# A change to a kernel

A Trainium2 kernel in Tile for eight cores. Each change is traced through the code before it is run; then its result is given, and at the end why.

## The inputs

From the reference program:

~~~python
D_MODEL = 2048
BATCH = 1
SEQ = 256
DEPTH = 1
MLA_HEADS = 16
MLA_QK_DIM = 128
MLA_V_DIM = 128
MLA_Q_RANK = 512
MLA_KV_RANK = 256
IDX_HEADS = 16
IDX_DIM = 64
IDX_TOPK_MAX = 256
Q_BLOCK = 128
GLA_HEADS = 4
GLA_KEY_DIM = D_MODEL // 2
GLA_VAL_DIM = D_MODEL
GLA_GATE_RANK = 16
GLA_GATE_TAU = 16.0
GLA_CHUNK = 64
FFN_HIDDEN = -(-8 * D_MODEL // (3 * 256)) * 256
N_MIXERS = 2
DEEPNORM_ALPHA = (2 * DEPTH) ** 0.25
DEEPNORM_BETA = (8 * DEPTH) ** -0.25
NORM_EPS = 1e-5
kernel_name = "hybrid_dsa_gla_deepnorm"
_drawn_inputs = setup_float32
def setup_float32(seed: int = 0) -> dict:
    key = jax.random.key(0)
    ks = iter(jax.random.split(key, 64))
    def nrm(shape, scale):
        return jax.random.normal(next(ks), shape, jnp.float32) * scale
    def gain(n):
        return 1.0 + nrm((n,), 0.02)
    D, F = D_MODEL, FFN_HIDDEN
    beta = DEEPNORM_BETA
    inp = {"x": nrm((BATCH, SEQ, D), 1.0)}
    inp["l0_w_in"] = nrm((D, MLA_Q_RANK + MLA_KV_RANK + IDX_DIM + IDX_HEADS), D ** -0.5)
    inp["l0_q_norm"] = gain(MLA_Q_RANK)
    inp["l0_kv_norm"] = gain(MLA_KV_RANK)
    inp["l0_w_uq"] = nrm((MLA_Q_RANK, MLA_HEADS * MLA_QK_DIM), MLA_Q_RANK ** -0.5)
    inp["l0_w_qidx"] = nrm((MLA_Q_RANK, IDX_HEADS * IDX_DIM), MLA_Q_RANK ** -0.5)
    inp["l0_w_uk"] = nrm((MLA_HEADS, MLA_QK_DIM, MLA_KV_RANK), MLA_KV_RANK ** -0.5)
    inp["l0_w_uv"] = nrm((MLA_HEADS, MLA_KV_RANK, MLA_V_DIM), MLA_KV_RANK ** -0.5)
    inp["l0_w_out"] = nrm((MLA_HEADS * MLA_V_DIM, D), beta * (MLA_HEADS * MLA_V_DIM) ** -0.5)
    inp["l0_ln1_g"] = gain(D)
    inp["l0_ln1_b"] = nrm((D,), 0.02)
    inp["l0_ffn_gate"] = nrm((D, F), D ** -0.5)
    inp["l0_ffn_up"] = nrm((D, F), D ** -0.5)
    inp["l0_ffn_down"] = nrm((F, D), beta * F ** -0.5)
    inp["l0_ln2_g"] = gain(D)
    inp["l0_ln2_b"] = nrm((D,), 0.02)
    inp["l1_w_in"] = nrm((D, 2 * GLA_KEY_DIM + 2 * GLA_VAL_DIM + GLA_GATE_RANK), D ** -0.5)
    inp["l1_w_gk_up"] = nrm((GLA_GATE_RANK, GLA_KEY_DIM), GLA_GATE_RANK ** -0.5)
    inp["l1_b_gk"] = nrm((GLA_KEY_DIM,), 0.1)
    inp["l1_head_norm"] = gain(GLA_VAL_DIM // GLA_HEADS)
    inp["l1_w_out"] = nrm((GLA_VAL_DIM, D), beta * GLA_VAL_DIM ** -0.5)
    inp["l1_ln1_g"] = gain(D)
    inp["l1_ln1_b"] = nrm((D,), 0.02)
    inp["l1_ffn_gate"] = nrm((D, F), D ** -0.5)
    inp["l1_ffn_up"] = nrm((D, F), D ** -0.5)
    inp["l1_ffn_down"] = nrm((F, D), beta * F ** -0.5)
    inp["l1_ln2_g"] = gain(D)
    inp["l1_ln2_b"] = nrm((D,), 0.02)
    return inp
def setup_float32(seed=0):
    import zlib
    import numpy as np
    out = dict(_drawn_inputs(seed))
    spreads = {}
    factors = {'l0_q_norm': 5.219,
     'l0_kv_norm': 8.0,
     'l0_ln1_g': 2.674,
     'l0_ln1_b': 2.734,
     'l0_ln2_g': 2.791,
     'l0_ln2_b': 2.75}
    for name, (base, spread) in spreads.items():
        noise = np.random.default_rng([zlib.crc32(name.encode()), seed]).standard_normal(out[name].shape)
        drawn = base * np.exp(spread * noise) if base else spread * noise
        out[name] = __import__('jax').numpy.asarray(drawn.astype(out[name].dtype))
    for name, factor in factors.items():
        out[name] = (out[name] * factor).astype(out[name].dtype)
    return out
def setup_inputs():
    return {k: jnp.asarray(v).astype(jnp.bfloat16) for k, v in setup_float32(0).items()}
~~~

## The kernel

This version passes the check below.

~~~python
from contextlib import ExitStack
import concourse.bass as bass
import concourse.masks as masks
from concourse import mybir
BF = mybir.dt.bfloat16
F32 = mybir.dt.float32
I32 = mybir.dt.int32
ACT = mybir.ActivationFunctionType
ALU = mybir.AluOpType
AX = mybir.AxisListType
ENG = mybir.EngineType
ALL = ("core_a", "core_b", "hbm")
EPS = 1e-5
ALPHA = 2.0 ** 0.25
NEG = -1.0e30
P = 106
def input_shard_spec():
    return {
        "l0_w_in": (None, ALL),
        "l0_w_uq": (None, ALL),
        "l0_w_uk": (ALL, None, None),
        "l0_w_uv": (ALL, None, None),
        "l0_w_out": (None, ALL),
        "l0_ffn_gate": (None, ALL),
        "l0_ffn_up": (None, ALL),
        "l0_ffn_down": (ALL, None),
    }
def kernel(tc, ins, outs):
    nc = tc.nc
    V, S, T, GP = nc.vector, nc.scalar, nc.tensor, nc.gpsimd
    out = outs[0]
    pid_v = nc.vector.partition_id()
    pid_s = nc.sync.partition_id()
    with ExitStack() as es:
        pool = es.enter_context(tc.sbuf_pool(name="sb", bufs=1))
        pp = es.enter_context(tc.psum_pool(name="ps", bufs=4))
        es_a = ExitStack()
        pool_a = es_a.enter_context(tc.sbuf_pool(name="sba", bufs=1))
        def sb(shape, dt, name):
            return pool.tile(shape, dt, name=name)
        def sa(shape, dt, name):
            return pool_a.tile(shape, dt, name=name)
        def bank(name, dt=F32):
            return pp.tile([128, 512 if dt == F32 else 1024], dt, name=name, tag="bank")
        def hold(name):
            return pp.tile([128, 512], F32, name=name, tag="hold", bufs=4)
        ld = nc.sync.dma_start
        OWN = sb([P, 8, 64], BF, "OWN")
        G = sb([P, 8, 512], BF, "G")
        GS = sb([128, 8, 4], F32, "GS")
        MK = sb([128, 4, 128], BF, "MK")
        O = {g: sb([128, 8, 2, n], BF, f"O{g}") for g, n in (("E", 64), ("A", 64), ("B", 128))}
        RG = {g: sb([128, 8, 2, n], BF, f"RG{g}") for g, n in (("E", 66), ("A", 64), ("B", 128))}
        SR = [sb([128, 8, 2], F32, f"SR{a}") for a in range(2)]
        RES = [sb([128, 256], BF, f"RES{a}") for a in range(2)]
        Y = [sb([128, 8, 256], BF, f"Y{a}") for a in range(2)]
        OU = [sb([128, 8, 256], BF, f"OU{a}") for a in range(2)]
        shared = [OWN, G, GS, MK] + list(O.values()) + list(RG.values()) + SR + RES + Y + OU
        cc = es.enter_context(
            tc.collective(
                replica_groups=[list(range(8))],
                shared_outs=[t[:] if t is not RG["E"] else t[:, :, :, 0:64] for t in shared],
                sems=len(shared) + 3,
            )
        )
        sems = list(cc.sems)
        es.enter_context(tc.manual_schedule(engines={ENG.PE, ENG.Pool, ENG.DVE, ENG.Activation, ENG.SP}))
        def bcast(dst, src, **kw):
            sem = sems.pop(0)
            inc = cc.remote_dma_broadcast_einops(dst, src, remote_sem=sem, **kw)
            cc.wait_inc(sem, inc, acquire=[dst])
        x_sb = sa([128, 2, 2, 1024], BF, "x_sb")
        xr = ins["x"][0].rearrange("(a p) d -> p a d", p=128)
        xh = ins["x"][0].rearrange("(a p) (h d) -> p a h d", p=128, h=2)
        wi = sa([128, 2, 8, P], BF, "wi")
        wir = ins["l0_w_in"].rearrange("(h p j) c -> p h j c", p=128, h=2)
        ld(out=x_sb[:, 0, 0], in_=xh[:, 0, 0])
        ld(out=wi[:, 0], in_=wir[:, 0])
        ld(out=x_sb[:, 0, 1], in_=xh[:, 0, 1])
        ld(out=wi[:, 1], in_=wir[:, 1])
        ld(out=x_sb[:, 1, 0], in_=xh[:, 1, 0])
        ld(out=x_sb[:, 1, 1], in_=xh[:, 1, 1])
        idb = sb([128, 128], BF, "idb")
        masks.make_identity(nc, idb[:])
        idf = sb([128, 128], F32, "idf")
        masks.make_identity(nc, idf[:])
        pi = sa([64, 4], I32, "pi")
        GP.iota(pi[:, 0:1], pattern=[[0, 1]], base=0, channel_multiplier=1)
        ui = sa([64, 240], I32, "ui")
        GP.iota(ui[:], pattern=[[1, 240]], base=-112, channel_multiplier=0)
        cm = sa([64, 64], BF, "cm")
        masks.make_causal_mask(nc, cm[:], mask_val=NEG)
        epsv = sb([128, 1], F32, "epsv")
        V.memset(epsv[:], EPS)
        dum = sb([128, 1], F32, "dum")
        rows = sa([1, 3, 848], BF, "rows")
        nc.scalar.dma_start(out=rows[:, 0, 0:512], in_=ins["l0_q_norm"].rearrange("(o n) -> o n", o=1))
        nc.scalar.dma_start(out=rows[:, 0, 512:768], in_=ins["l0_kv_norm"].rearrange("(o n) -> o n", o=1))
        S.activation(dum[:], epsv[:], ACT.Sqrt)
        junk = sb([128, 512], BF, "junk")
        V.memset(junk[:], 0.25)
        ones_b = sb([128, 1], BF, "ones_b")
        V.memset(ones_b[:], 1.0)
        V.memset(rows[:, 0, 768:848], 1.0)
        V.memset(rows[:, 1:3], 0.0)
        V.memset(rows[:, 1, 0:512], 1.0 / 512)
        V.memset(rows[:, 2, 512:768], 1.0 / 256)
        wq = sa([P, 5, 1024], BF, "wq")
        GP.memset(wq[64:P, 4, :], 0.0)
        wukn = sa([128, 2, 424], BF, "wukn")
        GP.memset(wukn[:], 0.0)
        wuq = sa([P, 5, 256], BF, "wuq")
        GP.memset(wuq[64:P, 4, :], 0.0)
        wuv = sa([P, 4, 2, 128], BF, "wuv")
        GP.memset(wuv[:, 0], 0.0)
        GP.memset(wuv[:, 3], 0.0)
        ld(out=wq[:, 0:4], in_=ins["l0_w_qidx"][0:424].rearrange("(r p) c -> p r c", p=P))
        ld(out=wq[0:88, 4], in_=ins["l0_w_qidx"][424:512])
        ld(out=wukn[:, :, 88:344], in_=ins["l0_w_uk"].rearrange("h d r -> d h r"))
        def warm(n, w=512):
            wp = bank("warm")
            for _ in range(n):
                T.matmul(wp[:, 0:w], junk[:, 0:128], junk[:, 0:w], start=True, stop=True)
        ones_f = sb([128, 128], F32, "ones_f")
        GP.memset(ones_f[:], 1.0)
        bdh = sa([128, 8, 64], BF, "bdh")
        bdl = sa([128, 8, 64], BF, "bdl")
        GP.memset(bdh[:], 0.0)
        GP.memset(bdl[:], 0.0)
        tm = sa([64, 65], F32, "tm")
        GP.memset(tm[:, 64:65], -1.0e29)
        warm(5)
        xT = sa([128, 2, 8, 256], BF, "xT")
        xv = x_sb[:].rearrange("p a h (q j) -> p a h j q", j=8)
        pj = [hold("pj0"), hold("pj1")]
        gcol = sa([P, 1], F32, "gcol")
        flg = sa([P, 2], BF, "flg")
        pay_o = sa([P, 8, 2, 2, 16], BF, "pay_o")
        pay = sa([P, 2, 256], BF, "pay")
        sq = sa([P, 256], BF, "sq")
        def x_tr(a, h):
            for j0, j1, eng in ((0, 5, V.tensor_copy), (5, 8, S.copy)):
                tp = bank("tp", BF)
                for j in range(j0, j1):
                    T.transpose(tp[:, (j - j0) * 128 : (j - j0) * 128 + 128], xv[:, a, h, j], idb[:])
                eng(
                    xT[:, h, j0:j1, a * 128 : a * 128 + 128],
                    tp[:, 0 : (j1 - j0) * 128].rearrange("p (j t) -> p j t", t=128),
                )
        def x_mm(a, h):
            for j in range(8):
                T.matmul(pj[a][:P, 0:128], wi[:, h, j], xT[:, h, j, a * 128 : a * 128 + 128], start=h == 0 and j == 0, stop=h == 1 and j == 7)
        def pay_own(a):
            pv = pj[a][:P, 0:128].rearrange("p (s t) -> p s t", t=16)
            S.mul(pay_o[:, :, 0, a], pv, gcol[:])
            V.scalar_tensor_tensor(out=pay_o[:, :, 1, a], in0=pv, scalar=gcol[:], in1=pay_o[:, :, 0, a], op0=ALU.mult, op1=ALU.subtract)
        def pay_nat(a):
            for l, eng in ((0, S.copy), (1, V.tensor_copy)):
                eng(pay[:, l, a * 128 : a * 128 + 128].rearrange("p (s t) -> p s t", t=16), pay_o[:, :, l, a])
        swp = sa([64, 64], F32, "swp")
        hsel = sa([P, 4], BF, "hsel")
        gsel = sa([P, 4], BF, "gsel")
        with nc.allow_low_precision("0/1 masks"):
            V.tensor_reduce(out=hsel[:], in_=idf[:P, 90:106].rearrange("p (i a) -> p a i", a=4), axis=AX.X, op=ALU.add)
            V.tensor_reduce(out=gsel[:], in_=idf[:P, 90:106].rearrange("p (g i) -> p g i", g=4), axis=AX.X, op=ALU.add)
        s0 = sa([128, 32], F32, "s0")
        V.tensor_reduce(out=s0[:], in_=idf[:].rearrange("p (q c) -> p c q", q=4), axis=AX.X, op=ALU.add)
        ksel = sa([P, 2, 64], BF, "ksel")
        V.tensor_copy(ksel[:, 0], idf[:P, 26:90])
        V.tensor_copy(ksel[:, 1], idf[:P, 26:90])
        rown_ = sa([1, 3, P], BF, "rown_")
        V.tensor_copy(rown_[:], rows[:, :, bass.ds(pid_v * P, P)])
        x_tr(0, 0)
        warm(5, 128)
        V.tensor_scalar(out=pi[:, 1:2], in0=pi[:, 0:1], scalar1=15, scalar2=None, op0=ALU.bitwise_and)
        V.tensor_scalar(out=pi[:, 2:3], in0=pi[:, 0:1], scalar1=16, scalar2=None, op0=ALU.bitwise_and)
        V.tensor_scalar(out=pi[:, 3:4], in0=pi[:, 0:1], scalar1=32, scalar2=None, op0=ALU.bitwise_and)
        pf = sa([64, 4], F32, "pf")
        V.tensor_copy(pf[:], pi[:])
        V.tensor_scalar(out=pf[:, 0:1], in0=pf[:, 2:3], scalar1=-8.0, scalar2=None, op0=ALU.mult)
        V.scalar_tensor_tensor(out=pf[:, 0:1], in0=pf[:, 3:4], scalar=4.0, in1=pf[:, 0:1], op0=ALU.mult, op1=ALU.add)
        V.tensor_tensor(out=pf[:, 0:1], in0=pf[:, 0:1], in1=pf[:, 1:2], op=ALU.subtract)
        x_mm(0, 0)
        x_tr(0, 1)
        gps = bank("gps")
        for i in range(3):
            T.matmul(gps[:P, i : i + 1], rown_[0:1, i], ones_b[0:1, 0:1], start=True, stop=True)
        V.tensor_copy(gcol[:], gps[:P, 0:1])
        V.tensor_copy(flg[:], gps[:P, 1:3])
        warm(3, 128)
        wdm = sa([64, 240], F32, "wdm")
        V.tensor_copy(wdm[:], ui[:])
        V.tensor_scalar(out=wdm[:], in0=wdm[:], scalar1=pf[:, 0:1], scalar2=0.0, op0=ALU.add, op1=ALU.is_gt)
        bia = sa([64, 128], F32, "bia")
        V.tensor_scalar(out=bia[:], in0=wdm[:, bass.ds(pid_v * (-16) + 112, 128)], scalar1=NEG, scalar2=None, op0=ALU.mult)
        x_mm(0, 1)
        x_tr(1, 0)
        x_tr(1, 1)
        x_mm(1, 0)
        pay_own(0)
        x_mm(1, 1)
        pay_own(1)
        pay_nat(0)
        bcast(OWN[:], pay_o[:].rearrange("p s l a t -> p s (l a t)"), rearrange="R p S f -> S p R f")
        pay_nat(1)
        bcast(G[:], pay[:].rearrange("p l t -> p (l t)"), repeat="R p f -> S p R f")
        for a in range(2):
            S.activation(sq[:, a * 128 : a * 128 + 128], pj[a][:P, 0:128], ACT.Square)
        warm(4, 128)
        stp = bank("stp")
        for a in range(2):
            T.matmul(stp[:, 2 * a : 2 * a + 2], sq[:, a * 128 : a * 128 + 128], flg[:], start=True, stop=True)
        spay = sa([128, 4], F32, "spay")
        V.tensor_copy(spay[:], stp[:, 0:4])
        V.tensor_copy(swp[:, 0:32], idf[:64, 32:64])
        V.tensor_copy(swp[:, 32:64], idf[:64, 0:32])
        c8 = sa([8, 8, 16], BF, "c8")
        V.tensor_copy(c8[:], idf[0:8, 0:8].unsqueeze(2).broadcast_to([8, 8, 16]))
        eq16 = sa([128, 16], F32, "eq16")
        V.tensor_reduce(out=eq16[:], in_=idf[:].rearrange("p (c q) -> p q c", c=8), axis=AX.X, op=ALU.add)
        bones = sb([128, 8, 16], F32, "bones")
        V.tensor_scalar(out=bones[:], in0=eq16[:].unsqueeze(1).broadcast_to([128, 8, 16]), scalar1=1.0 / 2048, scalar2=None, op0=ALU.mult)
        idn = sb([128, 128], BF, "idn")
        V.tensor_scalar(out=idn[:], in0=idf[:], scalar1=-1.0, scalar2=None, op0=ALU.mult)
        bcast(GS[:], spay[:], repeat="R p f -> S p R f")
        xo = sa([128, 2, 256], BF, "xo")
        lnrow = sa([16, 2, 128], BF, "lnrow")
        lnown = sa([2, 2, 128], BF, "lnown")
        ln2r = sa([8, 2, 256], BF, "ln2r")
        wo = sb([128, 16, 256], BF, "wo")
        wor = ins["l0_w_out"].rearrange("(h p) c -> p h c", p=128)
        gu = sb([128, 16, 1408], BF, "gu")
        gr = ins["l0_ffn_gate"].rearrange("(j p) c -> p j c", p=128)
        ur = ins["l0_ffn_up"].rearrange("(j p) c -> p j c", p=128)
        wd = sb([128, 6, 2048], BF, "wd")
        dr = ins["l0_ffn_down"]
        def ld_g(c0, c1, k0, k1):
            d0 = c0 - 64 if c0 >= 64 else 640 + c0
            ld(out=gu[:, k0:k1, d0 : d0 + c1 - c0], in_=gr[:, k0:k1, c0:c1])
        def ld_u(c0, c1, k0, k1):
            ld(out=gu[:, k0:k1, 704 + c0 : 704 + c1], in_=ur[:, k0:k1, c0:c1])
        def hold_g(c, k):
            GP.memset(gu[0:1, k, c : c + 1], 0.0)
        GP.memset(wuq[0:1, 0, 0:1], 0.0)
        ld(out=wuq[:, 0:4], in_=ins["l0_w_uq"][0:424].rearrange("(r p) c -> p r c", p=P))
        ld(out=wuq[0:88, 4], in_=ins["l0_w_uq"][424:512])
        uv = ins["l0_w_uv"].rearrange("h r v -> r h v")
        ld(out=wuv[88:106, 0], in_=uv[0:18])
        ld(out=wuv[:, 1], in_=uv[18:124])
        ld(out=wuv[:, 2], in_=uv[124:230])
        ld(out=wuv[0:26, 3], in_=uv[230:256])
        for k in range(0, 12, 4):
            ld_g(64, 448, k, k + 4)
            ld_u(0, 448, k, k + 4)
            if k == 4:
                ld(out=lnrow[:, 0], in_=ins["l0_ln1_g"].rearrange("(j p) -> j p", p=128))
                ld(out=lnrow[:, 1], in_=ins["l0_ln1_b"].rearrange("(j p) -> j p", p=128))
                ld(out=lnown[:, 0], in_=ins["l0_ln1_g"][bass.ds(pid_s * 256, 256)].rearrange("(j p) -> j p", p=128))
                ld(out=lnown[:, 1], in_=ins["l0_ln1_b"][bass.ds(pid_s * 256, 256)].rearrange("(j p) -> j p", p=128))
                ld(out=ln2r[:, 0], in_=ins["l0_ln2_g"].rearrange("(c n) -> c n", c=8))
                ld(out=ln2r[:, 1], in_=ins["l0_ln2_b"].rearrange("(c n) -> c n", c=8))
                ld(out=xo[:], in_=xr[:, :, bass.ds(pid_s * 256, 256)])
        for i in range(2):
            ld(out=wo[:, 8 * i : 8 * i + 8], in_=wor[:, 8 * i : 8 * i + 8])
        wl = sa([P, 2, 4, 32], BF, "wl")
        for l in range(2):
            GP.tensor_tensor(
                out=wl[:, l],
                in0=OWN[:, 7, l * 32 : l * 32 + 32].unsqueeze(1).broadcast_to([P, 4, 32]),
                in1=hsel[:].unsqueeze(2).broadcast_to([P, 4, 32]),
                op=ALU.mult,
            )
        wuk = sa([P, 4, 2, 128], BF, "wuk")
        for hh in range(2):
            tp = bank("tpk", BF)
            for r in range(4):
                T.transpose(tp[:P, r * 128 : r * 128 + 128], wukn[:, hh, r * P : r * P + P], idb[:])
            S.copy(wuk[:, :, hh], tp[:P, 0:512].rearrange("p (r d) -> p r d", r=4))
        qi = [hold("qi0"), hold("qi1")]
        for b in range(2):
            for mm in range(4):
                m = 4 * b + mm
                for l in range(2):
                    for r in range(5):
                        T.matmul(qi[b][:, mm * 32 : mm * 32 + 32], wq[:, r, m * 128 : m * 128 + 128], OWN[:, r, l * 32 : l * 32 + 32], start=mm == 0 and l == 0 and r == 0, stop=l == 1 and r == 4, skip_group_check=True)
            if b == 0:
                wcp = hold("wcp")
                for l in range(2):
                    T.matmul(wcp[:, 0:4], wl[:, l].rearrange("p a t -> p (a t)"), gsel[:], start=l == 0, stop=l == 1)
            qv = qi[b][:, 0:128].rearrange("p (m t) -> p m t", m=4)
            ms = slice(4 * b, 4 * b + 4)
            V.tensor_copy(bdh[0:64, ms, 0:32], qv[0:64])
            V.tensor_copy(bdh[64:128, ms, 32:64], qv[64:128])
            for e in range(2):
                ps, cs = slice(64 * e, 64 * e + 64), slice(32 * e, 32 * e + 32)
                V.tensor_tensor(out=bdl[ps, ms, cs], in0=qv[ps], in1=bdh[ps, ms, cs], op=ALU.subtract)
        kxp = bank("kxp")
        T.matmul(kxp[:, 0:512], ksel[:].rearrange("p a d -> p (a d)"), G[:, 7], start=True, stop=True)
        kx = sa([128, 512], BF, "kx")
        S.copy(kx[:], kxp[:])
        wsel = sa([128, 4, 32], F32, "wsel")
        V.tensor_tensor(
            out=wsel[:],
            in0=s0[:].unsqueeze(1).broadcast_to([128, 4, 32]),
            in1=wcp[:, 0:4].unsqueeze(2).broadcast_to([128, 4, 32]),
            op=ALU.mult,
        )
        kps, qps = [], []
        def k_mm(hh, n0, n1):
            if n0 == 0:
                kps.append(hold("kp"))
            for n in range(n0, n1):
                T.matmul(kps[hh][:, 0:256], wuk[:, n // 2, hh], G[:, 4 + n // 2, n % 2 * 256 : n % 2 * 256 + 256], start=n == 0, stop=n == 7)
        ss = sa([128, 2, 2], F32, "ss")
        rsd = sa([128, 2, 2], F32, "rsd")
        scq = sa([128, 2], F32, "scq")
        dg = sa([128, 2, 128], F32, "dg")
        k_mm(0, 0, 4)
        rls = []
        def lg_mm(g):
            lg = bank("lg")
            for mm in range(2):
                m = 2 * g + mm
                o_ = lg[64 * mm : 64 * mm + 64, 0:256]
                T.matmul(o_, bdh[:, m], kx[:, 0:256], start=True, stop=False)
                T.matmul(o_, bdh[:, m], kx[:, 256:512], start=False, stop=False)
                T.matmul(o_, bdl[:, m], kx[:, 0:256], start=False, stop=True)
            rl = sa([128, 256], F32, f"rl{g}")
            rls.append(rl)
            if g % 2 == 0:
                S.activation(rl[:], lg[:, 0:256], ACT.Relu)
            else:
                V.tensor_scalar(out=rl[:], in0=lg[:, 0:256], scalar1=0.0, scalar2=None, op0=ALU.max)
        sc = hold("sc")
        def sc_mm(g):
            for h in range(2):
                T.matmul(sc[:, h * 32 : h * 32 + 32], rls[g][:, h * 128 : h * 128 + 128], wsel[:, g], start=g == 0 and h == 0, stop=g == 3, skip_group_check=True)
        V.tensor_reduce(out=ss[:].rearrange("p a c -> p (a c)"), in_=GS[:].rearrange("p r c -> p c r"), axis=AX.X, op=ALU.add)
        lg_mm(0)
        S.activation(rsd[:], ss[:], ACT.Sqrt, bias=epsv[:])
        lg_mm(1)
        sc_mm(0)
        lg_mm(2)
        sc_mm(1)
        lg_mm(3)
        V.reciprocal(rsd[:], rsd[:])
        sc_mm(2)
        for a in range(2):
            S.mul(dg[:, a], idf[:], rsd[:, a, 1:2])
        k_mm(0, 4, 8)
        kr = sa([128, 2, 256], F32, "kr")
        S.copy(kr[:, 0], kps[0][:, 0:256])
        sc_mm(3)
        scs = sa([128, 64], F32, "scs")
        V.tensor_copy(scs[:], sc[:, 0:64])
        wt = bank("wt")
        T.transpose(wt[0:64, 0:128], scs[:], idf[:])
        W = sa([64, 128], F32, "W")
        V.tensor_tensor(out=W[:], in0=wt[0:64, 0:128], in1=bia[:], op=ALU.add)
        Wk = sa([64, 128], F32, "Wk")
        mx = sa([64, 64], F32, "mx")
        for i in range(8):
            src = W if i == 0 else Wk
            V.max(mx[:, 8 * i : 8 * i + 8], src[:])
            if i < 7:
                V.match_replace(out=Wk[:], in_to_replace=mx[:, 8 * i : 8 * i + 8], in_values=src[:], imm_value=-3.0e30)
        V.tensor_scalar(out=scq[:], in0=rsd[:, :, 0], scalar1=128.0 ** -0.5, scalar2=None, op0=ALU.mult)
        qh = sa([128, 2, 256], BF, "qh")
        ql = sa([128, 2, 256], BF, "ql")
        kh = sa([128, 2, 256], BF, "kh")
        kl = sa([128, 2, 256], BF, "kl")
        rkp = bank("rkp")
        for a in range(2):
            T.matmul(rkp[:, a * 128 : a * 128 + 128], ones_f[:], dg[:, a], start=True, stop=True)
        rk = sa([128, 256], F32, "rk")
        S.copy(rk[:], rkp[:, 0:256])
        k_mm(1, 0, 8)
        S.copy(kr[:, 1], kps[1][:, 0:256])
        for hh in range(2):
            GP.tensor_tensor(out=kr[:, hh], in0=kr[:, hh], in1=rk[:], op=ALU.mult)
        S.activation(dum[:], rsd[:, 0, 0:1], ACT.Exp)
        for hh in range(2):
            qp = hold("qp")
            n = 0
            for r in range(5):
                for l in range(2):
                    T.matmul(qp[:, 0:256], wuq[:, r, hh * 128 : hh * 128 + 128], G[:, r, l * 256 : l * 256 + 256], start=n == 0, stop=n == 9)
                    n += 1
            S.copy(qh[:, hh], qp[:, 0:256])
            qps.append(qp)
            S.copy(kh[:, hh], kr[:, hh])
            GP.tensor_tensor(out=kl[:, hh], in0=kr[:, hh], in1=kh[:, hh], op=ALU.subtract)
        vv = sa([128, 2, 2, 128], BF, "vv")
        def v_mm(a):
            vp = bank("vp")
            for r in range(4):
                T.matmul(vp[:, 0:256], G[:, 4 + r, a * 128 : a * 128 + 128], wuv[:, r].rearrange("p h v -> p (h v)"), start=r == 0, stop=r == 3)
            S.mul(vv[:, a].rearrange("p h v -> p (h v)"), vp[:, 0:256], rsd[:, a, 1:2])
        sw = bank("sw")
        T.matmul(sw[0:64, 0:64], swp[:], mx[:], start=True, stop=True)
        v_mm(0)
        v_mm(1)
        V.tensor_tensor(out=tm[:, 0:63], in0=sw[0:64, 62::-1], in1=mx[:, 0:63], op=ALU.min)
        V.tensor_tensor(out=tm[:, 63:64], in0=sw[0:64, 63:64], in1=mx[:, 63:64], op=ALU.max)
        thr = sa([64, 1], F32, "thr")
        V.tensor_reduce(out=thr[:], in_=tm[:], axis=AX.X, op=ALU.max)
        mneg = sa([64, 128], BF, "mneg")
        V.tensor_scalar(out=mneg[:], in0=W[:], scalar1=thr[:], scalar2=NEG, op0=ALU.is_lt, op1=ALU.mult)
        bcast(MK[:], mneg[:], repeat="R (j p) s -> S (R p) j s", sizes={"j": 4})
        hold_g(0, 12)
        ld_g(64, 448, 12, 16)
        ld_u(0, 448, 12, 16)
        for a in range(2):
            T.matmul(qps[a][:, 0:256], idn[:], qh[:, a], start=False, stop=True, skip_group_check=True)
            S.copy(ql[:, a], qps[a][:, 0:256])
        GR = {"E": (0, 64, 0, 64), "A": (64, 64, 64, 128), "B": (128, 128, 0, 256)}
        sps = {}
        for g, (t0, nt, pb, n) in GR.items():
            sp = hold(f"sp{g}")
            sps[g] = sp[pb : pb + nt, 0 : 2 * n].rearrange("p (h s) -> p h s", h=2)
            for hh in range(2):
                T.matmul(sps[g][:, hh], qh[:, hh, t0 : t0 + nt], kh[:, hh, 0:n], start=hh == 0, stop=False, skip_group_check=True)
                T.matmul(sps[g][:, hh], qh[:, hh, t0 : t0 + nt], kl[:, hh, 0:n], start=False, stop=False, skip_group_check=True)
                T.matmul(sps[g][:, hh], ql[:, hh, t0 : t0 + nt], kh[:, hh, 0:n], start=False, stop=False, skip_group_check=True)
                if g == "E":
                    T.matmul(sps[g][:, hh], idb[0:64, 0:64], cm[:], start=False, stop=hh == 1, skip_group_check=True)
        tpl = bank("tpl", BF)
        for i in range(2):
            T.transpose(tpl[:, i * 16 : i * 16 + 16], lnrow[:, i], idb[0:16, 0:16])
            T.transpose(tpl[:, 32 + i * 2 : 34 + i * 2], lnown[:, i], idb[0:2, 0:2])
        tpx = bank("tpx", BF)
        for m in range(2):
            for a in range(2):
                T.transpose(tpx[:, m * 256 + a * 128 : m * 256 + a * 128 + 128], xo[:, a, m * 128 : m * 128 + 128], idb[:])
        gb = sb([128, 16, 2], BF, "gb")
        lno = sb([128, 2, 2], F32, "lno")
        lna = sb([128, 2, 2], F32, "lna")
        xg = sb([128, 2, 256], F32, "xg")
        xres = sb([128, 2, 256], F32, "xres")
        nab = sb([128, 2, 6, 2], F32, "nab")
        g2b2 = sb([128, 2, 256], BF, "g2b2")
        def vecs():
            S.copy(lno[:].rearrange("p i m -> p (i m)"), tpl[:, 32:36])
            S.mul(lna[:].rearrange("p i m -> p (i m)"), tpl[:, 32:36], ALPHA)
            S.copy(gb[:], tpl[:, 0:32].rearrange("p (i k) -> p k i", i=2))
            for m in range(2):
                S.mul(xg[:, m], tpx[:, m * 256 : m * 256 + 256], lna[:, 0, m : m + 1])
            S.mul(xres[:], tpx[:, 0:512].rearrange("p (m t) -> p m t", m=2), ALPHA)
            S.copy(RG["E"][:, :, :, 64:66], gb[:].rearrange("p (r m) c -> p r m c", m=2))
        mxa, nb, su, rs, pe, tpp, pT, op = {}, {}, {}, {}, {}, {}, {}, {}
        for g, (t0, nt, pb, n) in GR.items():
            ps = slice(pb, pb + nt)
            mxa[g] = sa([128, 2], F32, f"mxa{g}")[ps]
            nb[g] = sa([128, 2], F32, f"nb{g}")[ps]
            su[g] = sa([128, 2], F32, f"su{g}")[ps]
            rs[g] = sa([128, 2], F32, f"rs{g}")[ps]
            pe[g] = [sa([128, n], BF, f"pe{g}{hh}")[ps] for hh in range(2)]
            pT[g] = sa([128, 2, max(n // 128, 1), nt], BF, f"pT{g}")
        def sm_mask(g):
            t0, nt, pb, n = GR[g]
            a = t0 // 128
            mkv = MK[:].rearrange("p (h a) s -> p a h s", a=2)[:, a, 0 : a + 1]
            for hh in range(2):
                T.matmul(sps[g][:, hh].rearrange("p (h s) -> p h s", h=a + 1), idb[:, pb : pb + nt], mkv, start=False, stop=hh == 1, skip_group_check=True)
        def sm_max(g):
            V.tensor_reduce(out=mxa[g], in_=sps[g], axis=AX.X, op=ALU.max)
        def sm_nb(g):
            t0, nt, pb, n = GR[g]
            a = t0 // 128
            V.tensor_scalar(out=nb[g], in0=mxa[g], scalar1=scq[pb : pb + nt, a : a + 1], scalar2=-1.0, op0=ALU.mult, op1=ALU.mult)
        def sm_exp(g):
            t0, nt, pb, n = GR[g]
            a = t0 // 128
            for hh in range(2):
                S.activation(pe[g][hh], sps[g][:, hh], ACT.Exp, bias=nb[g][:, hh : hh + 1], scale=scq[pb : pb + nt, a : a + 1], accum_out=su[g][:, hh : hh + 1])
        def sm_div(g, hh):
            V.reciprocal(rs[g][:, hh : hh + 1], su[g][:, hh : hh + 1])
            V.tensor_scalar(out=pe[g][hh], in0=pe[g][hh], scalar1=rs[g][:, hh : hh + 1], scalar2=None, op0=ALU.mult)
        def sm_tr(g, hh):
            t0, nt, pb, n = GR[g]
            tpp[g, hh] = bank("tpp", BF)
            w = min(n, 128)
            for s_ in range(max(n // 128, 1)):
                T.transpose(tpp[g, hh][0:w, s_ * nt : s_ * nt + nt], pe[g][hh][:, s_ * 128 : s_ * 128 + w], idb[pb : pb + nt, pb : pb + nt])
        def sm_pt(g, hh, eng):
            t0, nt, pb, n = GR[g]
            w = min(n, 128)
            eng(pT[g][0:w, hh].rearrange("p s t -> p (s t)"), tpp[g, hh][0:w, 0 : max(n // 128, 1) * nt])
        def sm_pv(g, hh):
            t0, nt, pb, n = GR[g]
            w = min(n, 128)
            ns = max(n // 128, 1)
            if hh == 0:
                op[g] = bank("op")
            for s_ in range(ns):
                T.matmul(op[g][:, hh * nt : hh * nt + nt], vv[0:w, s_, hh], pT[g][0:w, hh, s_], start=s_ == 0, stop=s_ == ns - 1)
        def sm_out(g, eng):
            nt = GR[g][1]
            oa = sa([128, 2, nt], BF, f"oo{g}")
            eng(oa[:], op[g][:, 0 : 2 * nt].rearrange("p (h t) -> p h t", h=2))
            bcast(O[g][:], oa[:], repeat="R p h f -> S p R h f")
        rw = sb([128, 2, 256], BF, "rw")
        r2 = sb([128, 2, 256], BF, "r2")
        mps = {}
        def w_mm(g):
            nt = GR[g][1]
            mps[g] = [bank("mp0"), bank("mp1")]
            for m in range(2):
                for h in range(16):
                    T.matmul(mps[g][m][:, 0:nt], wo[:, h, m * 128 : m * 128 + 128], O[g][:, h // 2, h % 2], start=h == 0, stop=h == 15)
        def rg_ev(g):
            t0, nt, pb, n = GR[g]
            rg = sb([128, 2, nt], BF, f"rg{g}")
            for m in range(2):
                V.scalar_tensor_tensor(out=rg[:, m], in0=mps[g][m][:, 0:nt], scalar=lno[:, 0, m : m + 1], in1=xg[:, m, t0 : t0 + nt], op0=ALU.mult, op1=ALU.add)
            bcast(RG[g][:, :, :, 0:nt], rg[:], repeat="R p m f -> S p R m f")
        def rw_ev(g):
            t0, nt, pb, n = GR[g]
            for m in range(2):
                V.tensor_tensor(out=rw[:, m, t0 : t0 + nt], in0=mps[g][m][:, 0:nt], in1=xres[:, m, t0 : t0 + nt], op=ALU.add)
            S.activation(r2[:, :, t0 : t0 + nt], rw[:, :, t0 : t0 + nt], ACT.Square)
        def stats(a):
            st = bank("st")
            for c, src in ((0, rw), (1, r2)):
                for m in range(2):
                    T.matmul(st[:, c : c + 1], src[:, m, a * 128 : a * 128 + 128], ones_b[:], start=m == 0, stop=m == 1)
            sl = sb([128, 2], F32, f"sl{a}")
            V.tensor_copy(sl[:], st[:, 0:2])
            bcast(SR[a][:], sl[:], repeat="R p f -> S p R f")
        sm_max("E")
        sm_nb("E")
        sm_exp("E")
        sm_mask("A")
        sm_mask("B")
        warm(3, 128)
        sm_max("A")
        for hh in range(2):
            sm_div("E", hh)
            sm_tr("E", hh)
        sm_nb("A")
        sm_exp("A")
        for hh in range(2):
            sm_pt("E", hh, V.tensor_copy)
            sm_pv("E", hh)
        sm_out("E", S.copy)
        hold_g(384, 0)
        ld_g(448, 704, 0, 8)
        vecs()
        sm_div("A", 0)
        sm_tr("A", 0)
        sm_div("A", 1)
        sm_tr("A", 1)
        for hh in range(2):
            sm_pt("A", hh, V.tensor_copy)
            sm_pv("A", hh)
        sm_out("A", V.tensor_copy)
        sm_max("B")
        sm_nb("B")
        sm_exp("B")
        gp2 = bank("gp2")
        T.matmul(gp2[:], c8[:].rearrange("p a b -> p (a b)"), ln2r[:].rearrange("p i n -> p (i n)"), start=True, stop=True)
        S.copy(g2b2[:], gp2[:].rearrange("p (i n) -> p i n", i=2))
        warm(8, 128)
        w_mm("E")
        rg_ev("E")
        for hh in range(2):
            sm_div("B", hh)
            sm_tr("B", hh)
        sm_pt("B", 0, V.tensor_copy)
        sm_pt("B", 1, S.copy)
        for hh in range(2):
            sm_pv("B", hh)
        sm_out("B", S.copy)
        rw_ev("E")
        S.activation(dum[:], su["B"][:, 0:1], ACT.Sqrt)
        hold_g(384, 8)
        ld_g(448, 704, 8, 16)
        w_mm("A")
        rg_ev("A")
        rw_ev("A")
        hold_g(1152, 0)
        ld_u(448, 704, 0, 8)
        ld_u(448, 704, 8, 16)
        ld_g(0, 64, 0, 16)
        ld(out=wd[0:64, 5], in_=dr[0:64])
        for q in range(4):
            ld(out=wd[:, 0:5, 512 * q : 512 * q + 512], in_=dr[64:704, 512 * q : 512 * q + 512].rearrange("(k p) c -> p k c", p=128))
        es_a.close()
        pool_b = es.enter_context(tc.sbuf_pool(name="sbb", bufs=1, reuse_waits="tile"))
        def sc_(shape, dt, name, bufs=1):
            return pool_b.tile(shape, dt, name=name, tag=name, bufs=bufs)
        hT = sc_([128, 6, 256], BF, "hT")
        lnb = []
        def ln1(a):
            su = sc_([128, 2], F32, f"lsu{a}")
            V.tensor_reduce(out=su[:], in_=SR[a][:].rearrange("p r c -> p c r"), axis=AX.X, op=ALU.add)
            V.tensor_scalar(out=su[:], in0=su[:], scalar1=1.0 / 2048, scalar2=None, op0=ALU.mult)
            nv = sc_([128, 2], F32, f"lnv{a}")
            V.scalar_tensor_tensor(out=nv[:, 0:1], in0=su[:, 0:1], scalar=su[:, 0:1], in1=su[:, 1:2], op0=ALU.mult, op1=ALU.subtract)
            S.activation(nv[:, 0:1], nv[:, 0:1], ACT.Sqrt, bias=epsv[:], scale=-1.0)
            V.reciprocal(nv[:, 0:1], nv[:, 0:1])
            V.tensor_scalar(out=nv[:, 1:2], in0=su[:, 0:1], scalar1=nv[:, 0:1], scalar2=-1.0, op0=ALU.mult, op1=ALU.mult)
            d2 = sc_([128, 2, 128], F32, f"d2{a}")
            for c in range(2):
                V.tensor_scalar(out=d2[:, c], in0=idf[:], scalar1=nv[:, c : c + 1], scalar2=None, op0=ALU.mult)
            return d2
        def ln1_bc(a, d2):
            bp = bank("bp")
            T.matmul(bp[:, 0:256], ones_f[:], d2[:].rearrange("p c t -> p (c t)"), start=True, stop=True)
            bc = sc_([128, 2, 128], F32, f"bc{a}")
            S.copy(bc[:], bp[:, 0:256].rearrange("p (c t) -> p c t", c=2))
            lnb.append(bc)
        accs = {}
        def gate_mm(g, i):
            if g != "A":
                accs[g, i] = hold("acc")
            acc = accs[g, i] if g != "A" else accs["E", i]
            w, o0 = {"E": (66, 0), "A": (64, 132), "B": (128, 0)}[g]
            for part in range(2 if i < 5 else 1):
                c0 = 768 * part + i * 128
                for k in range(16):
                    T.matmul(acc[:, o0 + part * w : o0 + part * w + w], gu[:, k, c0 : c0 + 128], RG[g][:, k // 2, k % 2], start=k == 0, stop=k == 15)
        def gate_ev(a, i):
            bc = lnb[a]
            ts = slice(a * 128, a * 128 + 128)
            n = 2 if i < 5 else 1
            t_ = sc_([128, 2, 128], F32, "t_", 3)
            if a == 0:
                acc = accs["E", i]
                av = acc[:, 0 : n * 66].rearrange("p (c t) -> p c t", c=n)
                V.tensor_copy(nab[:, 0:n, i], av[:, :, 64:66])
                V.tensor_tensor(out=t_[:, 0:n, 0:64], in0=av[:, :, 0:64], in1=bc[:, 0:1, 0:64].broadcast_to([128, n, 64]), op=ALU.mult)
                av = acc[:, 132 : 132 + n * 64].rearrange("p (c t) -> p c t", c=n)
                V.tensor_tensor(out=t_[:, 0:n, 64:128], in0=av, in1=bc[:, 0:1, 64:128].broadcast_to([128, n, 64]), op=ALU.mult)
            else:
                av = accs["B", i][:, 0 : n * 128].rearrange("p (c t) -> p c t", c=n)
                V.tensor_tensor(out=t_[:, 0:n], in0=av, in1=bc[:, 0:1].broadcast_to([128, n, 128]), op=ALU.mult)
            for c in range(n):
                V.scalar_tensor_tensor(out=t_[:, c], in0=bc[:, 1], scalar=nab[:, c, i, 0:1], in1=t_[:, c], op0=ALU.mult, op1=ALU.add)
            sg = sc_([128, 128], F32, "sg", 3)
            if i < 5:
                S.activation(sg[:], t_[:, 0], ACT.Silu, bias=nab[:, 0, i, 1:2])
                V.scalar_tensor_tensor(out=hT[:, i, ts], in0=t_[:, 1], scalar=nab[:, 1, i, 1:2], in1=sg[:], op0=ALU.add, op1=ALU.mult)
            else:
                S.activation(sg[64:128], t_[0:64, 0], ACT.Silu, bias=nab[0:64, 0, 5, 1:2])
                V.scalar_tensor_tensor(out=hT[0:64, i, ts], in0=t_[64:128, 0], scalar=nab[64:128, 0, 5, 1:2], in1=sg[64:128], op0=ALU.add, op1=ALU.mult)
        def resid(a):
            ts = slice(a * 128, a * 128 + 128)
            bc = lnb[a]
            t1 = sc_([128, 2, 128], F32, "t1", 2)
            V.tensor_tensor(out=t1[:], in0=rw[:, :, ts], in1=bc[:, 0:1].broadcast_to([128, 2, 128]), op=ALU.mult)
            V.tensor_tensor(out=t1[:], in0=t1[:], in1=bc[:, 1:2].broadcast_to([128, 2, 128]), op=ALU.add)
            xb = sc_([128, 2, 128], BF, f"xb{a}")
            for m in range(2):
                S.activation(xb[:, m], t1[:, m], ACT.Identity, scale=lna[:, 0, m : m + 1], bias=lna[:, 1, m : m + 1])
            return xb
        def resid_send(a, xb):
            tp = bank("tpr", BF)
            for m in range(2):
                T.transpose(tp[:, m * 128 : m * 128 + 128], xb[:, m], idb[:])
            rso = sc_([128, 256], BF, f"rso{a}")
            V.tensor_copy(rso[:], tp[:, 0:256])
            bcast(RES[a][:], rso[:], rearrange="R (S p) n -> S (R p) n")
        yss = [sc_([128, 2048], BF, f"ys{a}") for a in range(2)]
        yps = {}
        def down(a, q, k0, k1):
            if k0 == 0:
                yps[q] = bank("yp")
            yp = yps[q]
            for k in range(k0, k1):
                n = 128 if k < 5 else 64
                T.matmul(yp[:], hT[0:n, k, a * 128 : a * 128 + 128], wd[0:n, k, q * 512 : q * 512 + 512], start=k == 0, stop=k == 5)
            if k1 == 6:
                ys = yss[a]
                h0 = q * 512
                V.tensor_copy(ys[:, h0 : h0 + 256], yp[:, 0:256])
                S.copy(ys[:, h0 + 256 : h0 + 512], yp[:, 256:512])
        def ysend(a, c0, c1):
            bcast(
                Y[a][16 * c0 : 16 * c1],
                yss[a][:, c0 * 256 : c1 * 256].rearrange("p (c n) -> p c n", n=256),
                rearrange="R (S p) c n -> S (c p) R n",
            )
        zst = {}
        def zsum(a):
            z = bank("z")
            T.matmul(z[:, 0:256], idb[:], RES[a][:], start=True, stop=False)
            for r in range(8):
                T.matmul(z[:, 0:256], idb[:], Y[a][:, r], start=False, stop=r == 7)
            st = sc_([128, 2], F32, f"st{a}")
            zs = sc_([128, 256], F32, f"zs{a}")
            zq = sc_([128, 256], F32, f"zq{a}")
            V.tensor_scalar(out=zs[:], in0=z[:, 0:256], scalar1=1.0, scalar2=0.0, op0=ALU.mult, op1=ALU.add, accum_out=st[:, 0:1])
            V.scalar_tensor_tensor(out=zq[:], in0=zs[:], scalar=1.0, in1=zs[:], op0=ALU.mult, op1=ALU.mult, accum_out=st[:, 1:2])
            zst[a] = (st, zs)
        def ln2(a):
            st, zs = zst[a]
            mz = bank("mz")
            T.matmul(mz[:, 0:2], bones[:].rearrange("p a b -> p (a b)"), st[:], start=True, stop=True)
            m2 = sc_([128, 4], F32, f"m2{a}")
            V.tensor_scalar(out=m2[:, 0:2], in0=mz[:, 0:2], scalar1=-1.0, scalar2=None, op0=ALU.mult)
            V.scalar_tensor_tensor(out=m2[:, 2:3], in0=m2[:, 0:1], scalar=m2[:, 0:1], in1=m2[:, 1:2], op0=ALU.mult, op1=ALU.add)
            S.activation(m2[:, 3:4], m2[:, 2:3], ACT.Sqrt, bias=epsv[:], scale=-1.0)
            V.scalar_tensor_tensor(out=zs[:], in0=zs[:], scalar=m2[:, 0:1], in1=g2b2[:, 0], op0=ALU.add, op1=ALU.mult)
            V.reciprocal(m2[:, 3:4], m2[:, 3:4])
            zo = sc_([128, 256], BF, f"zo{a}")
            V.scalar_tensor_tensor(out=zo[:], in0=zs[:], scalar=m2[:, 3:4], in1=g2b2[:, 1], op0=ALU.mult, op1=ALU.add)
            return zo
        def finish(a, zo, c0, c1, q_):
            bcast(OU[a][:, c0:c1], zo[16 * c0 : 16 * c1], repeat="R (c p) n -> S (R p) c n", sizes={"c": c1 - c0})
            q_.dma_start(
                out=out[0, a * 128 : a * 128 + 128, 256 * c0 : 256 * c1],
                in_=OU[a][:, c0:c1].rearrange("p c n -> p (c n)"),
            )
        gate_mm("E", 0)
        stats(0)
        d20 = ln1(0)
        S.activation(dum[:], d20[:, 0, 0:1], ACT.Silu)
        gate_mm("E", 1)
        w_mm("B")
        rg_ev("B")
        rw_ev("B")
        gate_mm("E", 2)
        ln1_bc(0, d20)
        stats(1)
        gate_mm("A", 0)
        gate_ev(0, 0)
        gate_mm("A", 1)
        gate_ev(0, 1)
        gate_mm("A", 2)
        gate_ev(0, 2)
        for i in range(3, 6):
            gate_mm("E", i)
            gate_mm("A", i)
            gate_ev(0, i)
        gate_mm("B", 0)
        d21 = ln1(1)
        S.activation(dum[:], d21[:, 0, 0:1], ACT.Silu)
        gate_mm("B", 1)
        ln1_bc(1, d21)
        gate_ev(1, 0)
        gate_ev(1, 1)
        xbs = [resid(0), resid(1)]
        down(0, 0, 0, 6)
        down(0, 1, 0, 6)
        for a in range(2):
            resid_send(a, xbs[a])
        down(0, 2, 0, 6)
        down(0, 3, 0, 6)
        ysend(0, 0, 8)
        for i in range(2, 6):
            gate_mm("B", i)
            gate_ev(1, i)
            if i == 3:
                zsum(0)
                zo0 = ln2(0)
                S.activation(dum[:], zst[0][1][:, 0:1], ACT.Silu)
                finish(0, zo0, 0, 8, nc.sync)
        down(1, 0, 0, 5)
        down(1, 1, 0, 5)
        down(1, 0, 5, 6)
        down(1, 1, 5, 6)
        ysend(1, 0, 4)
        down(1, 2, 0, 6)
        ysend(1, 4, 6)
        down(1, 3, 0, 6)
        ysend(1, 6, 8)
        S.activation(dum[:], yss[1][:, 2047:2048], ACT.Sqrt, scale=0.0, bias=epsv[:])
        zsum(1)
        zo1 = ln2(1)
        finish(1, zo1, 0, 4, nc.sync)
        finish(1, zo1, 4, 8, nc.scalar)
~~~

## The check

Each version is built for the chip and then run in the instruction-level simulator with its race detector on. The run must end, and the outputs must be finite and agree with the reference within bounds. A version can fail by a data race, a semaphore race, a deadlock, NaN or inf, wrong values, a read of memory that it has not written, or a refusal by the build. The simulator fills memory that was never written with NaN and refuses most reads of bytes that still belong to an earlier tile. Tile gives a tile its slot at its first write; tiles of one tag take their slots in the order in which the code first writes them, while other ready work may be reordered; a deadlock over slots is found when the kernel is built.

## Change 1, to the kernel above

~~~diff
--- before.py
+++ after.py
@@ -396,10 +396,10 @@
             for r in range(4):
                 T.matmul(vp[:, 0:256], G[:, 4 + r, a * 128 : a * 128 + 128], wuv[:, r].rearrange("p h v -> p (h v)"), start=r == 0, stop=r == 3)
             S.mul(vv[:, a].rearrange("p h v -> p (h v)"), vp[:, 0:256], rsd[:, a, 1:2])
+        v_mm(0)
+        v_mm(1)
         sw = bank("sw")
         T.matmul(sw[0:64, 0:64], swp[:], mx[:], start=True, stop=True)
-        v_mm(0)
-        v_mm(1)
         V.tensor_tensor(out=tm[:, 0:63], in0=sw[0:64, 62::-1], in1=mx[:, 0:63], op=ALU.min)
         V.tensor_tensor(out=tm[:, 63:64], in0=sw[0:64, 63:64], in1=mx[:, 63:64], op=ALU.max)
         thr = sa([64, 1], F32, "thr")
@@ -439,14 +439,23 @@
         xres = sb([128, 2, 256], F32, "xres")
         nab = sb([128, 2, 6, 2], F32, "nab")
         g2b2 = sb([128, 2, 256], BF, "g2b2")
-        def vecs():
+        def vecs0():
             S.copy(lno[:].rearrange("p i m -> p (i m)"), tpl[:, 32:36])
             S.mul(lna[:].rearrange("p i m -> p (i m)"), tpl[:, 32:36], ALPHA)
-            S.copy(gb[:], tpl[:, 0:32].rearrange("p (i k) -> p k i", i=2))
             for m in range(2):
                 S.mul(xg[:, m], tpx[:, m * 256 : m * 256 + 256], lna[:, 0, m : m + 1])
+        def vecs1():
+            S.copy(gb[:], tpl[:, 0:32].rearrange("p (i k) -> p k i", i=2))
+            S.copy(RG["E"][:, :, :, 64:66], gb[:].rearrange("p (r m) c -> p r m c", m=2))
             S.mul(xres[:], tpx[:, 0:512].rearrange("p (m t) -> p m t", m=2), ALPHA)
-            S.copy(RG["E"][:, :, :, 64:66], gb[:].rearrange("p (r m) c -> p r m c", m=2))
+        def ld_c2(i, h=True):
+            k = 4 * (i % 4)
+            if h:
+                hold_g(384 if i < 4 else 1152, k)
+            if i < 4:
+                ld_g(448, 704, k, k + 4)
+            else:
+                ld_u(448, 704, k, k + 4)
         mxa, nb, su, rs, pe, tpp, pT, op = {}, {}, {}, {}, {}, {}, {}, {}
         for g, (t0, nt, pb, n) in GR.items():
             ps = slice(pb, pb + nt)
@@ -543,48 +552,42 @@
             sm_pt("E", hh, V.tensor_copy)
             sm_pv("E", hh)
         sm_out("E", S.copy)
-        hold_g(384, 0)
-        ld_g(448, 704, 0, 8)
-        vecs()
+        ld_c2(0)
         sm_div("A", 0)
         sm_tr("A", 0)
         sm_div("A", 1)
         sm_tr("A", 1)
+        sm_max("B")
+        vecs0()
+        vecs1()
         for hh in range(2):
             sm_pt("A", hh, V.tensor_copy)
             sm_pv("A", hh)
+        sm_nb("B")
         sm_out("A", V.tensor_copy)
-        sm_max("B")
-        sm_nb("B")
+        ld_c2(1)
         sm_exp("B")
         gp2 = bank("gp2")
         T.matmul(gp2[:], c8[:].rearrange("p a b -> p (a b)"), ln2r[:].rearrange("p i n -> p (i n)"), start=True, stop=True)
         S.copy(g2b2[:], gp2[:].rearrange("p (i n) -> p i n", i=2))
-        warm(8, 128)
         w_mm("E")
+        sm_div("B", 0)
         rg_ev("E")
-        for hh in range(2):
-            sm_div("B", hh)
-            sm_tr("B", hh)
+        ld_c2(2)
+        sm_div("B", 1)
+        sm_tr("B", 0)
+        sm_tr("B", 1)
         sm_pt("B", 0, V.tensor_copy)
         sm_pt("B", 1, S.copy)
+        rw_ev("E")
+        w_mm("A")
         for hh in range(2):
             sm_pv("B", hh)
         sm_out("B", S.copy)
-        rw_ev("E")
+        ld_c2(3)
+        rg_ev("A")
         S.activation(dum[:], su["B"][:, 0:1], ACT.Sqrt)
-        hold_g(384, 8)
-        ld_g(448, 704, 8, 16)
-        w_mm("A")
-        rg_ev("A")
         rw_ev("A")
-        hold_g(1152, 0)
-        ld_u(448, 704, 0, 8)
-        ld_u(448, 704, 8, 16)
-        ld_g(0, 64, 0, 16)
-        ld(out=wd[0:64, 5], in_=dr[0:64])
-        for q in range(4):
-            ld(out=wd[:, 0:5, 512 * q : 512 * q + 512], in_=dr[64:704, 512 * q : 512 * q + 512].rearrange("(k p) c -> p k c", p=128))
         es_a.close()
         pool_b = es.enter_context(tc.sbuf_pool(name="sbb", bufs=1, reuse_waits="tile"))
         def sc_(shape, dt, name, bufs=1):
@@ -685,6 +688,8 @@
         def zsum(a):
             z = bank("z")
             T.matmul(z[:, 0:256], idb[:], RES[a][:], start=True, stop=False)
+            if a == 1:
+                warm(6)
             for r in range(8):
                 T.matmul(z[:, 0:256], idb[:], Y[a][:, r], start=False, stop=r == 7)
             st = sc_([128, 2], F32, f"st{a}")
@@ -714,15 +719,23 @@
             )
         gate_mm("E", 0)
         stats(0)
-        d20 = ln1(0)
-        S.activation(dum[:], d20[:, 0, 0:1], ACT.Silu)
+        ld_c2(4)
+        for i in range(5, 8):
+            ld_c2(i, False)
         gate_mm("E", 1)
         w_mm("B")
         rg_ev("B")
         rw_ev("B")
+        d20 = ln1(0)
+        S.activation(dum[:], d20[:, 0, 0:1], ACT.Silu)
         gate_mm("E", 2)
+        stats(1)
+        GP.memset(gu[0:1, 0, 640:641], 0.0)
+        ld_g(0, 64, 0, 16)
+        ld(out=wd[0:64, 5], in_=dr[0:64])
+        for q in range(4):
+            ld(out=wd[:, 0:5, 512 * q : 512 * q + 512], in_=dr[64:704, 512 * q : 512 * q + 512].rearrange("(k p) c -> p k c", p=128))
         ln1_bc(0, d20)
-        stats(1)
         gate_mm("A", 0)
         gate_ev(0, 0)
         gate_mm("A", 1)
@@ -733,6 +746,7 @@
             gate_mm("E", i)
             gate_mm("A", i)
             gate_ev(0, i)
+        xbs = [resid(0)]
         gate_mm("B", 0)
         d21 = ln1(1)
         S.activation(dum[:], d21[:, 0, 0:1], ACT.Silu)
@@ -740,13 +754,13 @@
         ln1_bc(1, d21)
         gate_ev(1, 0)
         gate_ev(1, 1)
-        xbs = [resid(0), resid(1)]
+        xbs.append(resid(1))
         down(0, 0, 0, 6)
         down(0, 1, 0, 6)
+        down(0, 2, 0, 6)
+        down(0, 3, 0, 6)
         for a in range(2):
             resid_send(a, xbs[a])
-        down(0, 2, 0, 6)
-        down(0, 3, 0, 6)
         ysend(0, 0, 8)
         for i in range(2, 6):
             gate_mm("B", i)
~~~

### Trace

1. Hunks in order.
 - `sw` moves after `v_mm(0)`, `v_mm(1)`: order of tag "bank" becomes vp, vp, sw.
 - `vecs` splits into `vecs0` (lno, lna, xg) and `vecs1` (gb, RG E columns 64:66, xres). `ld_c2(i)` is new and loads a 4-row block of `gu`.
 - Attention tail: `sm_max("B")` and both vecs move between `sm_tr` and `sm_pt` of A; `warm(8, 128)` goes; `w_mm("A")` precedes `sm_pv` of B; `rw_ev("E")` precedes `sm_out("B")`; the late weight loads leave this place.
 - `zsum(1)` gains `warm(6)` inside z's group.
 - Main part: `ld_c2(4..7)` after `stats(0)`; `ln1(0)` after `rw_ev("B")`; `stats(1)` before `ln1_bc(0)`; the loads of gate columns 0:64 and of wd follow.
 - `resid(0)` precedes `gate_mm("B", 0)`; both `resid_send` calls follow `down(0, 3, ...)`.

2. `sw` hunk. PE now runs two `vp` groups, then `T.matmul(sw[0:64, 0:64], swp[:], mx[:])`. `v_mm` reads G, `wuv` and `rsd`, all produced earlier in the code. The tag has four slots: `wt` is released by the V op producing W, `rkp` by `S.copy(rk[:], ...)`, and `vp` by `S.mul(vv...)`. Neither vp waits for the top-k on V, so nothing points back from `sw` to V in a cycle. Only PE order changes.

3. Are all columns of `gu` still written? `k = 4 * (i % 4)` gives 0, 4, 8, 12 for i = 0..3 and again for i = 4..7. For i < 4, `ld_g(448, 704, k, k + 4)` has d0 = 384 and fills 384:640. For i ≥ 4, `ld_u` fills 1152:1408. `ld_g(0, 64, 0, 16)` has d0 = 640 and fills 640:704. With the first-stage 0:384 and 704:1152 (rows 0–11 in the loop, 12–15 after MK), all 1408 columns by 16 rows are covered.

4. Is one read too early? `gate_mm` reads c0 = i·128 and 768 + i·128. For i = 0 that is 0:128 and 768:896; for i = 2 it is 256:384 and 1024:1152, the end of stage one. The first reader of 384 or 1152 is i = 3, which stands after every `ld_c2` call. For i = 5 columns 640:768 are read, with 640:704 loaded after `stats(1)` and ahead of the i loop. `wd` is loaded before `down(0, 0, 0, 6)`. Each read follows its write in program order, so Tile makes the semaphore.

5. The memsets: `hold_g(384 ...)` or `hold_g(1152 ...)` touches the first element of the block loaded next, on partition 0, row k, and `gu[0:1, 0, 640:641]` touches the first element of gate columns 0:64. Memset then DMA is a write after write on the same tile, which Tile tracks. With `h=False` no memset exists and the load simply overwrites unwritten bytes. GpSimd writes SBUF only, which is legal.

6. Bank slots in the attention tail. Live at `sm_tr("A", 0)` are tpl and tpx. The other two are released by `sm_pt("E", 1)` and `sm_out("E", S.copy)`. So tppA0 and tppA1 fit before vecs. This is tight: does S need PE's A transposes first? S order is exp A, out E, vecs0, vecs1; none reads tppA. Then op A takes a slot given up by tpl, tpx or tppA0. The suspicion of a slot cycle ends here.

7. Continuing: gp2, mp0E, mp1E beside op A fill four. tppB0 takes op A's slot after `sm_out("A", V.tensor_copy)`; tppB1 takes gp2's after `S.copy(g2b2[:], ...)`. That copy sits after `sm_exp("B")`, which needs only `sm_nb("B")` on V, placed before `sm_out("A")`. mp0A and mp1A need two slots out of tppB0, tppB1, mp0E, mp1E; the releasing lines `sm_pt("B", 0)`, `sm_pt("B", 1)` and `rw_ev("E")` all precede `w_mm("A")`. op B is a third tile and a fourth slot remains for it.

8. Engine orders. V: max B, pt A0, pt A1, nb B, out A, div B0, rg E, div B1, pt B0, rw E, rg A, rw A. PE: pv A, gp2, w E, tr B0, tr B1, w A, pv B. rg E needs w E, which comes before the B transposes; div B1 comes before tr B0. S: exp B, g2b2, pt B1, Square E, out B, Sqrt, Square A. Every edge goes forward in this list.

9. Across cores: `w_mm("A")` waits for O A from all cores before the local O B is sent. O A is sent by `sm_out("A")` from lines that wait on no O B. `w_mm("E")` waits only for O E. The same holds on each core, so no ring forms. The engine that issues `remote_dma_broadcast_einops` and the body of `wait_inc` are not printed; the call order O E, O A, RG E, O B, RG A, SR0, RG B, SR1 is the same as before, and 4+3+3+2+2+(1+3)+(1+2) = 21 pops meet 18+3 semaphores.

10. New reads of vecs: xg is first read in `rg_ev("E")`, xres in `rw_ev("E")`, RG E columns 64:66 in `gate_mm("E", 0)`; all follow both vecs. The local write of 64:66 is disjoint from the remote bytes 0:64, which is what `shared_outs` names.

11. Main part. `stats(0)` reads rw and r2 for tokens 0:128, written by `rw_ev("E")` and `rw_ev("A")`. `ln1(0)` now waits for SR0 after `rg_ev("B")` on V; SR0 is sent by `stats(0)`, earlier. `stats(1)` reads tokens 128:256 from `rw_ev("B")`, also earlier. `ln1_bc(0, d20)` still appends `lnb[0]` before `gate_ev(0, 0)`, and `ln1_bc(1, d21)` appends second.

12. Pool b. No `sa` tile is named after `es_a.close()`: the late loads use gu and wd, and `warm` uses junk, all from `sb`. The O B send from `ooB` may still be in flight; `reuse_waits="tile"` makes the reuser wait on that tile, and the send depends on nothing from pool b.

13. `resid(0)` reads `lnb[0]`, rw and lna, which exist; t1 has two buffers for two calls. Both `resid_send` transposes take a bank after the yp tiles, each evacuated by its V and S copies in `down`. RES arrives before `zsum`, which still waits for it.

14. `warm(6)` within z's group: z has `start=True, stop=False`, and warm's `start=True` lands in another live tile. The Trainium skill's PSUM page confines the clearing to the bank × quadrants written, and two live tiles do not share a bank, so z's partial sum stays. z and wp need two of four slots; yp tiles are released by copies issued before.

15. Weighing. No operand shape or dtype is new, and the arithmetic is unchanged. The riskiest new access is `w_mm("A")` taking two banks ahead of op B, closed by `rw_ev("E")` standing just before it; next is the later loading of columns 384 and 1152, closed by i = 3 coming after every load. No fault is found; a pass is expected, the remaining doubt being the unprinted broadcast helper.

Verdict before the run: it passes the check (chance of passing: 88 in 100).

### Result

The version passed the check.

## Why change 1 passed

A near version deadlocked:

~~~text
concourse.bass_interp.DeadlockException: Deadlock detected!
Tile mp1_860 (needed by I-877, InstMatmult from kernel.py::519) is waiting for a slot of tag 'bank' of pool 'ps' (bufs=4); all of that tag's slots are held by gp2_801, mp0_803, mp0_859, mp1_804.
If the tiles on a line above must be live at the same time, raise bufs= for their tag or give some of them another tag.
Core 0, ins I-878, InstMatmult from kernel.py::519 deadlocked waiting for instruction I-877, InstMatmult from kernel.py::519 to start in instruction I-878
Core 0, ins I-879, InstMatmult from kernel.py::519 deadlocked waiting for instruction I-878, InstMatmult from kernel.py::519 to start in instruction I-879
[cut]
~~~

From that version to this one:

~~~diff
--- before.py
+++ after.py
@@ -560,4 +560,5 @@
         sm_max("B")
         vecs0()
+        vecs1()
         for hh in range(2):
             sm_pt("A", hh, V.tensor_copy)
@@ -569,4 +570,5 @@
         gp2 = bank("gp2")
         T.matmul(gp2[:], c8[:].rearrange("p a b -> p (a b)"), ln2r[:].rearrange("p i n -> p (i n)"), start=True, stop=True)
+        S.copy(g2b2[:], gp2[:].rearrange("p (i n) -> p i n", i=2))
         w_mm("E")
         sm_div("B", 0)
@@ -576,7 +578,7 @@
         sm_tr("B", 0)
         sm_tr("B", 1)
-        vecs1()
         sm_pt("B", 0, V.tensor_copy)
         sm_pt("B", 1, S.copy)
+        rw_ev("E")
         w_mm("A")
         for hh in range(2):
@@ -586,7 +588,5 @@
         rg_ev("A")
         S.activation(dum[:], su["B"][:, 0:1], ACT.Sqrt)
-        rw_ev("E")
         rw_ev("A")
-        S.copy(g2b2[:], gp2[:].rearrange("p (i n) -> p i n", i=2))
         es_a.close()
         pool_b = es.enter_context(tc.sbuf_pool(name="sbb", bufs=1, reuse_waits="tile"))
~~~

The easiest place to break is `w_mm("A")`, which takes two tiles of the four-slot tag "bank". Before it come `gp2` and the two tiles of `w_mm("E")`.

In the near version `S.copy(g2b2[:], gp2[:]...)` stood after `rw_ev("A")`, and `rw_ev("E")`, the last reader of E's pair, stood after `rg_ev("A")`. The message shows the result: `mp1_860` waits while `gp2_801`, `mp0_803`, `mp1_804` and `mp0_859` hold every slot. Read against the code, 803 and 804 are E's pair and 859 is A's first tile. The cycle is then: V is in `rg_ev("A")`, which needs A's `mp1`, so it never reaches `rw_ev("E")`. The copy of `gp2` is queued on S behind the Square of `rw_ev("A")`, which needs the same `mp1`.

The passing version puts the `gp2` copy directly after its matmul and `rw_ev("E")` before `w_mm("A")`, so three of the four holders have earlier releases. Either move alone is not run. `tpl` and `tpx` are not among the holders, so the `vecs1()` move likely was not needed for this deadlock. The deciding rule, that a slot whose tile's last access is a read, as for these four, is freed only after that last reader in engine order, agrees with the message: for each of the four holders, the last reader in the code is still queued. The deadlock is found at build, so no program results.

On a chip. No chip run of this version is shown, and a pass in the simulator leaves that open.

The trace in hindsight. Step 7 decided it: it names `S.copy(g2b2[:], ...)` for gp2 and `rw_ev("E")` before `w_mm("A")`, the two releases the near version lacked; step 8's engine orders recount correctly. One false step: step 15 says "No operand shape or dtype is new", yet `ld_c2` loads blocks of 4 rows by 256 columns where the old calls loaded 8 rows by 256. It does no harm. The 21 pops against 18+3 in step 9 recount. Step 9 left open the unprinted `wait_inc`: it declares the count and itself holds no engine; the pass settles the broadcast calls as far as the simulator goes.

To carry over. When work on a slotted PSUM tag is reordered, list for each new tile the last reader of every earlier tile still live, and check that not all of the tag's slots are held by tiles whose last reader is queued on its engine behind something that needs the new tile.
